# A change to a kernel

A Trainium2 kernel in raw Bass. Each change is traced through the code before it is run; then its result is given, and at the end why.

## The inputs

From the reference program:

~~~python
D_MODEL = 1024
BATCH = 1
SEQ = 256
DEPTH = 2
N_MIXERS = 4
GRID_W = 64
CONV_K = 5
NORM_EPS = 1e-6
GDN_HEADS = 8
GDN_DK = 128
GDN_DV = 128
GDN_CHUNK = 64
GDN_QK = GDN_HEADS * GDN_DK
GDN_V = GDN_HEADS * GDN_DV
GDN_CONV_CH = 2 * GDN_QK + GDN_V
GDN_IN = GDN_CONV_CH + GDN_V + 4 * GDN_HEADS
SSD_INNER = 2 * D_MODEL
SSD_HEADDIM = 64
SSD_HEADS = SSD_INNER // SSD_HEADDIM
SSD_GROUPS = 4
SSD_STATE = 128
SSD_CHUNK = 64
SSD_BC = SSD_GROUPS * SSD_STATE
SSD_CONV_CH = SSD_INNER + 2 * SSD_BC
SSD_IN = SSD_INNER + SSD_CONV_CH + 2 * SSD_HEADS
SWA_HEADS = 16
SWA_KV_HEADS = 4
SWA_HEADDIM = 64
SWA_WINDOW = 128
SWA_IN = (SWA_HEADS + 2 * SWA_KV_HEADS) * SWA_HEADDIM
SWA_OUT = SWA_HEADS * SWA_HEADDIM
ROPE_THETA = 10000.0
NA_HEADS = 16
NA_HEADDIM = 64
NA_ROWS = 8
NA_COLS = 16
NA_WIDTH = NA_HEADS * NA_HEADDIM
NA_IN = 3 * NA_WIDTH
PEER_HEADS = 8
PEER_NKEYS = 128
PEER_EXPERTS = PEER_NKEYS * PEER_NKEYS
PEER_QDIM = 256
PEER_HALF = PEER_QDIM // 2
PEER_TOPK = 16
~~~

The reference program's inputs, by name, type and shape:

~~~text
x: float32 [1, 256, 1024]
norm_mix: float32 [2, 1024]
norm_ffn: float32 [2, 1024]
norm_final: float32 [1024]
gdn_w_in: float32 [1, 1024, 4128]
gdn_conv: float32 [1, 5, 3072]
gdn_a_log: float32 [1, 2, 8]
gdn_dt_bias: float32 [1, 2, 8]
gdn_norm: float32 [1, 128]
gdn_w_out: float32 [1, 1024, 1024]
ssd_w_in: float32 [1, 1024, 5184]
ssd_conv: float32 [1, 5, 3072]
ssd_conv_b: float32 [1, 3072]
ssd_a_log: float32 [1, 2, 32]
ssd_dt_bias: float32 [1, 2, 32]
ssd_d: float32 [1, 32]
ssd_norm: float32 [1, 2048]
ssd_w_out: float32 [1, 2048, 1024]
swa_w_in: float32 [0, 1024, 1536]
swa_sink: float32 [0, 16]
swa_w_out: float32 [0, 1024, 1024]
na_w_in: float32 [0, 1024, 3072]
na_rpb: float32 [0, 16, 15, 31]
na_w_out: float32 [0, 1024, 1024]
peer_w_q: float32 [2, 1024, 2048]
peer_keys: float32 [2, 8, 2, 128, 128]
peer_u: float32 [2, 16384, 1024]
peer_v: float32 [2, 16384, 1024]
~~~

## The kernel

This version passes the check below. Parts that the changes do not touch are left out, as marked.

~~~python
from contextlib import ExitStack
import numpy as np
import concourse.bass as bass
from concourse import mybir
F32 = mybir.dt.float32
F32R = mybir.dt.float32r
U32 = mybir.dt.uint32
ALU = mybir.AluOpType
ACT = mybir.ActivationFunctionType
AX = mybir.AxisListType
P = 128
D = 1024
KD = D // P
T = 256
NT = T // P
EPS = 1e-6
# ... lines 17 to 44 left out
def weight_stream(a):
    order = []
    for hf in range(2):
        order += [(("gz", hf, k), a["gdn_z"][hf, k]) for k in range(KD // 2)]
    order += [(("gq", m), a["gdn_qkv"][m]) for m in range(GC)]
    order += [(("go", k), a["gdn_out"][k]) for k in range(GH)]
    tables = []
    def peer(lyr):
        run = [(("pq", lyr, m), a["peer_wq"][lyr, m]) for m in range(HP)]
        tables.append(len(order) + len(run))
        return run + [None] * (2 * P)
    order += peer(0)
    order += [(("sx", m), a["ssd_xbc"][m]) for m in range(SC)]
    for nb in range(SG):
        order += [(("sz", nb, k), a["ssd_z"][nb, k]) for k in range(KD // 2)]
    order += [(("so", k), a["ssd_out"][k]) for k in range(SX)]
    order += peer(1)
    return order, {o[0]: n for n, o in enumerate(order) if o is not None}, tables
def hybrid_encoder(nc, a, out):
    order, at, tables = weight_stream(a)
    ctx = ExitStack()
    with ctx:
# ... lines 67 to 71 left out
        def cutter(tensor, size):
            at_column = [0]
            def take(*shape, dt=None):
                n = int(np.prod(shape))
                v = tensor[:, at_column[0]:at_column[0] + n]
                at_column[0] += n
                assert at_column[0] <= size, at_column
                if dt is not None:
                    v = v.bitcast(dt)
                if len(shape) > 1:
                    names = "abcd"[:len(shape)]
                    v = v.rearrange(f"p ({' '.join(names)}) -> p {' '.join(names)}", **dict(zip(names, shape)))
                return v
            take.at = at_column
            return take
        def system(direction, head, chunk):
            return (direction * GH + head) * NT + chunk
        def flat(v, names):
            return v.rearrange(f"p {names} -> p ({names})")
        x_sb = sb("x_sb", [P, NT, D])
        hT = [sb("hT_" + s, [P, KD, T], F32R) for s in ("hi", "lo")]
        ring = sb("ring", [P, RING, D])
        w_part = [sb("w_" + s, [P, SPLIT, D // 2], F32R) for s in ("hi", "lo")]
        p_ag = [sb("p_ag_" + s, [P, 2, T], F32R) for s in ("hi", "lo")]
        const = sb("const", [P, C_ALL, P])
        arena = sb("arena", [P, P * T])
        work = sb("work", [P, 2304])
        small = sb("small", [P, 1660])
        h_tok = arena[:, 14336:14336 + NT * D].rearrange("p (t d) -> p t d", t=NT)
        h_junk = arena[:, 18432:18432 + D]
        last_gain = ring[:, 0, :]
        ident = const[:, C_EYE, :]
        upper = const[:, C_UPI, :]
        lower = const[:, C_LOI, :]
        ones = const[:, C_ONE, :]
# ... lines 107 to 113 stand in the diff
        g_conv = tiny(GC, TAPS)
        g_bias, g_alog, g_nega = (tiny(2 * GH) for _ in range(3))
        g_z, g_mx, g_ab, g_g, g_beta, g_gc, g_gt, g_wx, g_eg, g_egq = (g_tiny(NT, 2 * GH) for _ in range(10))
        take = cutter(work, 2304)
        levels = take((LEVELS + 1) * P // 2).bitcast(mybir.dt.float16).rearrange("p (l d) -> p l d", d=P)
        g_wg = take(KD, 4 * GH)
        g_gain = take(1, P)
        take = cutter(arena, P * T)
        g_feat = take(GC, T)
        g_tok = take(NT, GC, P)
        g_siluz = take(NT, D)
        g_AT = take(GSYS, P)
        g_T = take(GSYS, P)
        g_TT = take(GSYS, P)
        g_Y = take(GSYS, P)
        spare = take(2048)
        g_acc = flat(g_Y, "s d")[:, 0:4 * T].rearrange("p (s w) -> p s w", s=4)
        g_E = g_feat[:, 2 * GH:3 * GH, :]
        g_tmp = g_Y[:, 0:16, :]
        g_PTb = spare.rearrange("p (h c d) -> p h c d", h=GH, c=NT)
        g_mask = g_tok[:, 0, 0:GH, :]
        g_AP = g_AT[:, 0:GPAIR, :]
        g_Af = g_AT[:, GPAIR:2 * GPAIR, :]
        g_X = g_T[:, 0:GPAIR, :]
        g_XT = g_T[:, GPAIR:2 * GPAIR, :]
        g_YM = g_Y[:, 0:GPAIR, :]
        def solved(d, h, c):
            return g_TT[:, 2 * (h * NT + c) + 1 - d, :]
        def newest(level, first, count=1):
            b = 1 << level
            v = g_TT[:, 2 * first:2 * (first + count), :]
            pairs = [[2 * P, count]] if count > 1 else []
# ... lines 146 to 156 left out
        s_conv = tiny(SC, TAPS)
        s_cbias = tiny(SC)
        s_wg = work[:, 0:KD * 2 * SH].rearrange("p (k c) -> p k c", k=KD)
        s_bias, s_alog, s_nega, s_D = tiny(2 * SH), tiny(2 * SH), tiny(2 * SH), tiny(SH)
        s_dt, s_da, s_ac, s_nac = (tiny(NT, 2 * SH) for _ in range(4))
        over_g = cutter(g_scratch, 512)
        s_z, s_mx, s_ab = (over_g(NT, 2 * SH) for _ in range(3))
        s_ss, s_ms, s_root, s_inv, s_new, s_rstd = (tiny(NT, SG) for _ in range(6))
# ... lines 165 to 194 left out
        p_live_end = take.at[0]
# ... lines 196 to 209 left out
        hi_ready, lo_ready = sem("hi_ready"), sem("lo_ready")
        half_used = sem("half_used")
        dve_chain = sem("dve_chain")
        n_sq, n_mean, n_rooted, n_h, n_hTps, n_hT = (sem("n_" + s) for s in (
            "squares", "mean", "root", "h", "hT_psum", "hT"))
        row_hi, row_lo, picks, n_hTlo, oT_lo, keys_loaded, s_wg_loaded = sem("row_hi"), sem("row_lo"), sem("picks"), sem("n_hT_lo"), sem("oT_lo"), sem("keys_loaded"), sem("s_wg_loaded")
        x_added = sem("x_added")
# ... lines 217 to 228 left out
        def _(sp):
            sp.dma_start(x_sb[:, :, :], a["x"]).then_inc(x_loaded, 16)
            def load_unit(n):
                if n >= RING:
                    sp.wait_ge(lo_ready, 2 * (n - RING + 1))
                sp.dma_start(ring[:, n % RING, :], order[n][1]).then_inc(landed[n % RING], 16)
            def load_tables(lyr):
                n0 = tables[lyr]
                U, V = a["peer_u"][lyr], a["peer_v"][lyr]
                def one(k, table, i, it=0, tiles=0):
                    sp.wait_ge(lo_ready, it * 8 + 2 * (n0 + k - RING + 1))
                    src = table[bass.ds(it * tiles + i, 1)].rearrange("a p c -> p (a c)") if tiles else table[i]
                    sp.dma_start(ring[:, (n0 + k) % RING, :], src).then_inc(landed[(n0 + k) % RING], 16)
                for base, table in ((0, U), (P, V)):
                    with sp.Fori(0, P // 4) as it:
                        for q in range(4):
                            one(base + q, table, q, it, 4)
            n = 0
            while n < len(order):
                if order[n] is None:
                    load_tables(0 if n == tables[0] else 1)
                    n += 2 * P
                else:
                    load_unit(n)
                    n += 1
            sp.wait_ge(half_used, 2 * len(order))
            sp.dma_start(last_gain, a["norm_final"].partition_broadcast(P)).then_inc(last_gain_loaded, 16)
            sp.wait_ge(SEM["finished"], 1)
            sp.dma_start(out, x_sb[:, :, :]).then_inc(SEM["stored"], 16)
            sp.wait_ge(SEM["stored"], 16)
        @block.tensor
        def _(pe):
            def mm(o, w, r, first=True, last=True):
                return pe.matmul(o, w, r, start=first, stop=last)
            def part_mm(o, w, r, first, last):
                mm(o, w(0), r(0), first, False)
                mm(o, w(0), r(1), False, False)
                return mm(o, w(1), r(0), False, last)
            def half(n, hf, it=0, step=0):
# ... lines 268 to 275 stand in the diff
                            last = pe.transpose(PS[b][:, (2 * kk + t) * P:(2 * kk + t + 1) * P],
                                                h_tok[:, t, k * P:(k + 1) * P], ident)
                    last.then_inc(n_hTps, 1)
            def await_h(fresh, k):
                if fresh is not None:
                    pe.wait_ge(n_hTlo, KD * fresh + k + 1)
            def by_token(name, bank, fresh=None):
                for q in range(KD // 2):
                    for kk in range(2):
                        k = 2 * q + kk
                        s = half(at[(*name, q)], kk)
                        await_h(fresh, k)
                        for t in range(NT):
                            last = part_mm(PS[bank + t][:, :], lambda p: hT[p][:, k, t * P:(t + 1) * P],
                                           lambda p: w_part[p][:, s, :], k == 0, k == KD - 1)
                        last.then_inc(half_used, 1)
            def columns(o, n, it=0, step=0, fresh=None):
                for hf in range(2):
                    s = half(n, hf, it, step)
                    for kk in range(KD // 2):
                        k = KD // 2 * hf + kk
                        await_h(fresh, k)
                        last = part_mm(o, lambda p: w_part[p][:, s, kk * P:(kk + 1) * P],
                                       lambda p: hT[p][:, k, :], k == 0, k == KD - 1)
                    last.then_inc(half_used, 1)
            def rows_of(n, src, first, last_one, it=0, step=0):
                for hf in range(2):
                    s = half(n, hf, it, step)
                    for t in range(NT):
                        last = part_mm(PS[4 + 2 * t + hf][:, :], lambda p: src(p, t),
                                       lambda p: w_part[p][:, s, :], first, last_one)
                    last.then_inc(half_used, 1)
            def by_channel(name, bank, fresh=None):
                columns(PS[bank][:, 0:T], at[name], fresh=fresh)
            def out_row(name, k, tiles):
                rows_of(at[(name, k)], lambda p, t: hT[p][:, k % KD, t * P:(t + 1) * P], k == 0, k == tiles - 1)
# ... lines 312 to 318 left out
            def gdn():
                for hf in range(2):
                    by_token(("gz", hf), 4 + 2 * hf, None if hf else 0)
# ... lines 322 to 467 left out
                for k in range(GH):
                    out_row("go", k, GH)
            def ssd():
# ... lines 471 to 485 left out
                def decay_sums():
                    pe.wait_ge(SEM["s_da"], 1)
                    f, r = slice(0, SH), slice(SH, 2 * SH)
# ... lines 489 to 500 left out
                for m in range(SC):
                    if m >= CONV_BANKS:
                        pe.wait_ge(SEM["s_conved"], m - CONV_BANKS + 1)
                    by_channel(("sx", m), m % CONV_BANKS)
# ... lines 505 to 527 left out
                def y_head(h):
# ... lines 529 to 532 left out
                    o = slice(h % SR * SP_, (h % SR + 1) * SP_)
# ... lines 534 to 538 left out
                def gate_half(h):
# ... lines 540 to 543 left out
                    s = half(at[("sz", nb, q)], kk)
# ... lines 545 to 547 left out
                    last.then_inc(half_used, 1)
# ... lines 549 to 569 left out
                for k in range(SX):
                    if k % 2 == 0:
                        pe.wait_ge(oT_lo, 4 + k // 2 + 1)
                    out_row("so", k, SX)
                    if k % 2 and k // 2 + 4 < SX // 2:
                        turn_y(k // 2 + 4)
            def route(lyr):
                for m in range(HP):
                    if m >= 2:
                        pe.wait_ge(SEM["p_q"], HP * lyr + m - 1)
                    by_channel(("pq", lyr, m), 4 + m % 2, None if m else 2 * lyr + 1)
# ... lines 581 to 597 left out
            def experts(lyr):
                n0 = tables[lyr]
# ... lines 600 to 635 left out
                    values(lyr, i, n1 + i, first=i == 0)
                with pe.Fori(0, P // 4 - 2) as it:
                    for i in range(4, 8):
                        values(lyr, i, n1 + i, it, 4)
                for i in range(P - 4, P):
                    values(lyr, i, n1 + i, last_one=i == P - 1)
            pe.wait_ge(const_loaded, 32)
            turn_h(0)
            gdn()
            turn_h(1)
            route(0)
            experts(0)
            turn_h(2)
            ssd()
            turn_h(3)
            route(1)
            experts(1)
        @block.vector
        def _(dve):
            chain = [0]
            def link(ins):
                chain[0] += 1
                ins.then_inc(dve_chain, 1)
                dve.wait_ge(dve_chain, chain[0])
            def wide(v, n):
                return v.rearrange("p (a o) -> p a o", o=1).to_broadcast([v.shape[0], v.shape[1], n])
            def rows(v, n):
                return v.rearrange("p (o c) -> p o c", o=1).to_broadcast([v.shape[0], n, v.shape[1]])
            def polish(ms, root, inv, new, rstd, signal=None):
                link(dve.reciprocal(inv, root))
                link(dve.tensor_tensor(new, inv, inv, ALU.mult))
                link(dve.tensor_tensor(new, new, ms, ALU.mult))
# ... lines 668 to 681 stand in the diff
                    dve.scalar_tensor_tensor(hT[1][:, k, :], PS[k // 2][:, (k % 2) * T:(k % 2 + 1) * T], norm_w[:, i, k:k + 1],
                                             hT[0][:, k, :].bitcast(F32), ALU.mult, ALU.subtract).then_inc(n_hTlo, 1)
            def rest_of_rows(i, heads):
                dve.wait_ge(row_hi, i + 1)
                dve.tensor_tensor(row[1][0:heads, :], PS[7][0:heads, :], row[0][0:heads, :].bitcast(F32),
                                  ALU.subtract).then_inc(row_lo, 1)
            def rest_of_oT(base, gi):
                dve.wait_ge(oT_ready, base + gi + 1)
                b = gi % 4
                dve.tensor_tensor(hT[1][:, 2 * b:2 * b + 2, :], PS[b][:, :].rearrange("p (e t) -> p e t", e=2),
                                  hT[0][:, 2 * b:2 * b + 2, :].bitcast(F32), ALU.subtract).then_inc(oT_lo, 1)
            def rest_of_unit(n, it=0, step=0):
                for hf in range(2):
                    rest_of_half(n, hf, it, step)
            def rest_of_half(n, hf, it=0, step=0):
                dve.wait_ge(hi_ready, it * step + (2 * n + hf + 1))
                s = (2 * n + hf) % SPLIT
# ... lines 699 to 707 stand in the diff
                dve.wait_ge(centred, m + 1)
                bank = PS[m % CONV_BANKS]
                for j in (0, 1, 3, 4):
                    s = j - TAPS // 2
                    lo, hi = max(0, -s), T - max(0, s)
                    o = acc[:, m % 4, lo:hi]
                    ins = dve.scalar_tensor_tensor(o, bank[:, lo + s:hi + s], taps[:, m, j:j + 1], o, ALU.mult, ALU.add)
                    if j < TAPS - 1:
                        link(ins)
                    else:
                        ins.then_inc(conved, 1)
            def gdn():
                dve.wait_ge(SEM["g_gate_ps"], 1)
                dve.wait_ge(small_loaded, 16 * N_SMALL)
                logits = PS[3][:, 0:64].rearrange("p (t c) -> p t c", t=NT)
                link(dve.tensor_tensor(g_z, logits[:, :, 0:16], rows(g_bias, NT), ALU.add))
                link(dve.tensor_scalar(g_mx, g_z, 0.0, None, ALU.max))
                dve.scalar_tensor_tensor(g_ab, g_mx, -2.0, g_z, ALU.mult, ALU.add).then_inc(SEM["g_gateb"], 1)
                dve.wait_ge(SEM["g_gact"], 1)
                link(dve.tensor_tensor(g_z, g_mx, g_ab, ALU.add))
                dve.scalar_tensor_tensor(g_g, g_z, -1.0, rows(g_nega, NT), ALU.mult, ALU.mult).then_inc(SEM["g_gg"], 1)
                def tok_copy(gi):
                    dve.wait_ge(SEM["g_tokps"], gi + 1)
                    dve.tensor_copy(g_tok[:, :, 2 * gi:2 * gi + 2, :],
                                    PS[4 + gi % 3][:, :].rearrange("p (t e d) -> p t e d", t=NT, e=2)
                                    ).then_inc(SEM["g_toksb"], 1)
                for m in range(GC):
                    conv(m, g_acc, g_conv, SEM["g_centred"], SEM["g_conved"])
                    if m >= 5 and m % 2:
                        tok_copy((m - 5) // 2)
                    if m == 8:
                        dve.wait_ge(SEM["g_cum"], 1)
                        link(dve.tensor_copy(flat(g_gc, "t c"), PS[3][:, 0:32]))
                        dve.tensor_tensor(flat(g_gt, "t c"), PS[3][:, 32:64], flat(g_gc, "t c"), ALU.subtract).then_inc(SEM["g_cumsb"], 1)
# ... lines 742 to 745 left out
                dve.tensor_scalar(g_ms, g_ss, 1.0, EPS, ALU.mult, ALU.add).then_inc(SEM["g_mean"], 1)
                dve.wait_ge(SEM["g_root"], 1)
                polish(g_ms, g_root, g_inv, g_new, g_rstd)
# ... lines 749 to 754 left out
                link(dve.tensor_scalar(g_egq, g_eg, P ** -0.5, None, ALU.mult))
                def decay(h):
                    dve.wait_ge(SEM["g_bc"], h + 1)
                    tmp = g_tmp[:, 2 * (h % 2):2 * (h % 2) + 2, :]
                    for c in range(NT):
                        lo = slice(c * P, (c + 1) * P)
                        dve.tensor_scalar(g_E[:, h, lo], PS[h % 2][:, lo], g_gc[:, c, h:h + 1], 0.0, ALU.subtract, ALU.min)
                        last = dve.tensor_scalar(tmp[:, c, :], PS[h % 2][:, T + c * P:T + (c + 1) * P],
                                                 g_gc[:, c, GH + h:GH + h + 1], 0.0, ALU.subtract, ALU.min)
                    last.then_inc(SEM["g_dexp"], 1)
                    dve.wait_ge(SEM["g_dexp"], h + 1)
                    dve.tensor_tensor(g_E[:, h, :], g_E[:, h, :], flat(tmp, "c d"), ALU.add).then_inc(SEM["g_logE"], 1)
                def system_rows(h):
# ... lines 768 to 779 left out
                    if h % 2:
                        s = slice(4 * (h // 2), 4 * (h // 2) + 4)
# ... lines 782 to 794 left out
                def extend(n):
# ... lines 796 to 804 left out
                    if level in (0, LEVELS - 1):
                        last = dve.tensor_tensor(v, v, change, ALU.subtract)
                    else:
                        for e in range(2):
                            last = dve.tensor_tensor(v[:, :, :, e, :], v[:, :, :, e, :], change[:, :, :, e, :], ALU.subtract)
# ... lines 810 to 829 left out
                for q4 in range(4):
# ... lines 831 to 834 left out
                    link(dve.tensor_tensor(vp, bank(q4), quad(g_eg, q4, c), ALU.mult))
                    dve.tensor_tensor(vp, g_tok[:, c, 2 * GH + h0:2 * GH + h0 + 4, :], vp, ALU.subtract).then_inc(SEM["g_v1"], 1)
# ... lines 837 to 844 left out
                for t in range(NT):
                    for b in (2 * t, 2 * t + 1):
                        dve.wait_ge(SEM["g_Ops"], b + 1)
                        q = (1 - t) * GH + 4 * (b % 2)
                        dve.tensor_tensor(g_o[:, 4 * b:4 * b + 4, :], bank(4 + b), g_inter[:, q:q + 4, :], ALU.add).then_inc(SEM["g_O"], 1)
                    s = slice(t * GH, (t + 1) * GH)
                    dve.wait_ge(SEM["g_osum"], t + 1)
                    dve.tensor_scalar(ms[:, s], ss[:, s], 1.0 / P, EPS, ALU.mult, ALU.add).then_inc(SEM["g_omean"], 1)
                    dve.wait_ge(SEM["g_oroot"], t + 1)
                    polish(ms[:, s], root[:, s], inv[:, s], new[:, s], rstd[:, s])
                    link(dve.tensor_tensor(g_o[:, s, :], g_o[:, s, :], wide(rstd[:, s], P), ALU.mult))
# ... lines 856 to 861 left out
                residual(at[("go", GH - 1)])
            def ssd():
                dve.wait_ge(SEM["s_gate_ps"], 1)
                logits = PS[3][:, 0:128].rearrange("p (t c) -> p t c", t=NT)
                link(dve.tensor_tensor(s_z, logits, rows(s_bias, NT), ALU.add))
                link(dve.tensor_scalar(s_mx, s_z, 0.0, None, ALU.max))
                dve.scalar_tensor_tensor(s_ab, s_mx, -2.0, s_z, ALU.mult, ALU.add).then_inc(SEM["s_gateb"], 1)
                dve.wait_ge(SEM["s_gact"], 1)
                link(dve.tensor_tensor(s_dt, s_mx, s_ab, ALU.add))
# ... lines 871 to 875 left out
                for m in range(SC):
# ... lines 877 to 879 left out
                    if m == 8:
                        dve.wait_ge(SEM["s_cum"], 1)
                        link(dve.tensor_copy(flat(s_ac, "t c"), PS[3][:, 0:128]))
# ... lines 883 to 894 left out
                def decay(h):
# ... lines 896 to 898 left out
                    for st in range(NT):
                        for d in range(2):
                            last = dve.tensor_scalar(s_E[:, h % 2, st, d, :], PS[h % 2][:, d * T + st * P:d * T + (st + 1) * P],
                                                     s_ac[:, st, d * SH + h:d * SH + h + 1], 0.0, ALU.subtract, ALU.min)
# ... lines 903 to 914 left out
                def group_out(g):
                    for lt in range(NT):
                        dve.wait_ge(SEM["s_yps"], SR * (g + 1))
                        v = slice(g * 512, (g + 1) * 512)
                        if lt == 0:
                            dve.wait_ge(SEM["s_skip"], SR * (g + 1))
                        dve.tensor_tensor(s_y[:, lt, v], PS[2 + 2 * (g % 2) + lt][:, :], s_skip[:, lt, v], ALU.add).then_inc(SEM["s_y"], 1)
                def gate_rest(h):
                    rest_of_half(at[("sz", 0, 0)] + h // 2 + 2, h % 2)
                dve.wait_ge(lo_ready, 2 * at[("sz", 0, 2)])
# ... lines 925 to 940 left out
                dve.tensor_scalar(s_ms, s_ss, 1.0 / 512, EPS, ALU.mult, ALU.add).then_inc(SEM["s_mean"], 1)
                dve.wait_ge(SEM["s_root"], 1)
                polish(s_ms, s_root, s_inv, s_new, s_rstd)
# ... lines 944 to 951 left out
                residual(at[("so", SX - 1)])
            def top16(rows4):
# ... lines 954 to 957 left out
                link(all_four(lambda v, top, idx: dve.max(top[:, 0:8], v)))
                all_four(lambda v, top, idx: dve.max_index(idx[:, 0:8], top[:, 0:8], v))
                link(all_four(lambda v, top, idx: dve.match_replace(v, top[:, 0:8], v, NEG)))
                link(all_four(lambda v, top, idx: dve.max(top[:, 8:16], v)))
                return all_four(lambda v, top, idx: dve.max_index(idx[:, 8:16], top[:, 8:16], v))
            def route(lyr):
# ... lines 964 to 968 left out
                link(last)
                link(dve.tensor_copy(flat(p_idxf, "t h k"), flat(p_idx, "t h k")))
# ... lines 971 to 974 left out
                for t in range(NT):
                    hs = slice(t * PH, (t + 1) * PH)
                    link(dve.tensor_tensor(p_cand[:, hs, :].rearrange("p h (a b) -> p h a b", a=TOPK),
                                           first[:, hs].to_broadcast(grid), second[:, hs].to_broadcast(grid), ALU.add))
                for r0 in range(0, NT * PH, 4):
                    last = top16([(p_cand[:, r, :], p_best[:, r, :], p_pos[:, r, :]) for r in range(r0, r0 + 4)])
                link(last)
                dve.tensor_tensor(p_gate, p_best, p_best[:, :, 0:1].to_broadcast([P, NT * PH, TOPK]),
                                  ALU.subtract).then_inc(SEM["p_ex"], 1)
                link(dve.tensor_scalar(p_ab[:, 0], p_pos, 4, None, ALU.logical_shift_right))
                link(dve.tensor_scalar(p_ab[:, 1], p_pos, 15, None, ALU.bitwise_and))
                link(dve.tensor_copy(flat(p_abf, "e h k"), flat(p_ab, "e h k")))
# ... lines 987 to 990 left out
                for e in range(2):
                    place = p_abf[:, e].rearrange("p h (k o) -> p h k o", o=1)
                    link(dve.tensor_tensor(hot, place.to_broadcast(full), lane.to_broadcast(full), ALU.is_equal))
                    names = idx[:, :, e, :].rearrange("p h (o k) -> p h o k", o=1)
                    link(dve.tensor_tensor(hot, hot, names.to_broadcast(full), ALU.mult))
                    link(dve.tensor_reduce(p_key[:, e], hot, AX.X, ALU.add))
                dve.wait_ge(SEM["p_exd"], lyr + 1)
                link(dve.tensor_reduce(p_sum, p_gate, AX.X, ALU.add))
                link(dve.reciprocal(p_rsum, p_sum))
# ... lines 1000 to 1048 left out
            def experts(lyr):
                n0 = tables[lyr]
# ... lines 1051 to 1054 left out
                def parts(i, it=0, tiles=0):
                    if tiles or i >= 2:
                        dve.wait_ge(half_used, it * 8 + 2 * (n1 + i - 1))
                    v = flat(p_map[:, bass.ds(it * tiles + i, 1), :], "i t") if tiles else p_map[:, i, :]
                    link_in_loop(dve.tensor_copy(p_ag[0][:, i % 2, :], v), it, tiles, P * lyr + i)
                    dve.tensor_tensor(p_ag[1][:, i % 2, :], v, p_ag[0][:, i % 2, :].bitcast(F32),
                                      ALU.subtract).then_inc(SEM["p_ag"], 1)
                dve.wait_ge(SEM["p_mul"], 64 * (lyr + 1))
                parts(0)
                parts(1)
                for i in range(EARLY + T // 4, P):
                    dve.wait_ge(SEM["p_gelu"], P * lyr + i + 1)
                    dve.tensor_tensor(p_map[:, i, :], p_act[:, i % 2, :], p_map[:, i, :], ALU.mult).then_inc(SEM["p_gated"], 1)
                dve.wait_ge(SEM["p_gated"], (P - EARLY) * (lyr + 1))
                dve.wait_ge(lo_ready, 2 * (n1 + 2))
                with dve.Fori(0, P // 4 - 1) as it:
                    for i in range(4):
                        rest_of_unit(n1 + i + 2, it, 8)
                        parts(i + 2, it, 4)
                for i in range(P - 4, P - 2):
                    rest_of_unit(n1 + i + 2)
                    parts(i + 2)
                residual(n3 - 1)
            dve.wait_ge(x_loaded, 16)
            norm(0)
            gdn()
            norm(1)
            route(0)
            experts(0)
            norm(2)
            ssd()
            norm(3)
# ... lines 1087 to 1092 stand in the diff
            ins.then_inc(SEM["finished"], 1)
        @block.scalar
        def _(act):
            def copy(o, i, scale=1.0):
                return act.activation(o, i, ACT.Copy, scale=scale)
            def split_half(n, hf, it=0, step=0):
                if n >= len(order):
                    return
                if hf == 0:
                    act.wait_ge(landed[n % RING], it * (step * 16 // (2 * RING)) + 16 * (n // RING + 1))
                if 2 * n + hf >= SPLIT:
                    act.wait_ge(half_used, it * step + (2 * n + hf + 1 - SPLIT))
                copy(w_part[0][:, (2 * n + hf) % SPLIT, :], ring[:, n % RING, hf * 512:(hf + 1) * 512]).then_inc(hi_ready, 1)
            def split(n, it=0, step=0):
# ... lines 1107 to 1119 stand in the diff
                if i == 0:
                    act.wait_ge(x_loaded, 16)
                norm_squares(i)
                if i == 0:
                    split(0)
                    split(1)
                    act.wait_ge(const_loaded, 32)
                for k in range(KD):
                    act.wait_ge(n_hTps, 4 * i + k // 2 + 1)
                    copy(hT[0][:, k, :], PS[k // 2][:, (k % 2) * T:(k % 2 + 1) * T], norm_w[:, i, k:k + 1]).then_inc(n_hT, 1)
            def rows_out(heads):
                copy(row[0][0:heads, :], PS[7][0:heads, :]).then_inc(row_hi, 1)
                copy(pick, const[0:SH, C_EYE, 0:SH]).then_inc(picks, 1)
            def softplus_tail(ab, exps, n):
                act.activation(ab, ab, ACT.Exp).then_inc(exps, 1)
                act.wait_ge(exps, n)
                return act.activation(ab, ab, ACT.Ln, bias=1.0)
            def gdn():
                for hf in range(2):
                    for q in range(KD // 2):
                        split(at[("gz", hf, q)] + 2)
                    act.wait_ge(half_used, 2 * (at[("gz", hf, 3)] + 1))
                    for t in range(NT):
                        act.activation(g_siluz[:, t, hf * 512:(hf + 1) * 512], PS[4 + 2 * hf + t][:, :], ACT.Silu).then_inc(SEM["g_zs"], 1)
                copy(g_TT, const[:, C_EYE:C_EYE + 1, :].to_broadcast([P, GSYS, P])).then_inc(SEM["g_eye"], 1)
                act.wait_ge(small_loaded, 16 * N_SMALL)
                act.wait_ge(SEM["g_gateb"], 1)
                act.activation(g_beta, PS[3][:, 0:64].rearrange("p (t c) -> p t c", t=NT)[:, :, 16:32], ACT.Sigmoid).then_inc(SEM["g_betas"], 1)
                act.activation(g_nega, g_alog, ACT.Exp)
                softplus_tail(g_ab, SEM["g_gexp"], 1).then_inc(SEM["g_gact"], 1)
                def silu(m):
                    act.wait_ge(SEM["g_conved"], m + 1)
                    act.activation(g_feat[:, m, :], g_acc[:, m % 4, :], ACT.Silu).then_inc(SEM["g_silued"], 1)
                for m in range(GC):
                    split_half(at[("gq", m)] + 2, 0)
                    act.wait_ge(half_used, 2 * (at[("gq", m)] + 1))
                    copy(g_acc[:, m % 4, :], PS[m % CONV_BANKS][:, 0:T], g_conv[:, m, 2:3]).then_inc(SEM["g_centred"], 1)
                    split_half(at[("gq", m)] + 2, 1)
                    if m:
                        silu(m - 1)
                    if m >= 7 and m % 2 and (m - 7) // 2 < GH:
# ... lines 1161 to 1164 left out
                        for t in range(NT):
                            for e in range(2):
                                last = act.activation(h_junk[:, (2 * t + e) * P:(2 * t + e + 1) * P], g_tok[:, t, 2 * gi + e, :],
                                                      ACT.Square, accum_out=g_ss[:, t, 2 * gi + e:2 * gi + e + 1])
# ... lines 1169 to 1175 left out
                act.activation(g_root, g_ms, ACT.Sqrt).then_inc(SEM["g_root"], 1)
# ... lines 1177 to 1203 left out
                for t in range(NT):
                    for s in range(t * GH, (t + 1) * GH):
                        if s % 4 == 0:
                            act.wait_ge(SEM["g_O"], s // 4 + 1)
                        last = act.activation(g_sq[:, s, :], g_o[:, s, :], ACT.Square, accum_out=g_ss[:, 0, s:s + 1])
                    last.then_inc(SEM["g_osum"], 1)
                    act.wait_ge(SEM["g_omean"], t + 1)
                    s = slice(t * GH, (t + 1) * GH)
                    act.activation(g_root[:, 0, s], g_ms[:, 0, s], ACT.Sqrt).then_inc(SEM["g_oroot"], 1)
# ... lines 1213 to 1215 left out
                for k in range(GH):
                    split(at[("go", k)] + 2)
            def ssd():
# ... lines 1219 to 1224 left out
                for m in range(SC):
                    split_half(at[("sx", m)] + 2, 0)
                    act.wait_ge(half_used, 2 * (at[("sx", m)] + 1))
                    copy(s_acc[:, m % 4, :], PS[m % CONV_BANKS][:, 0:T], s_conv[:, m, 2:3]).then_inc(SEM["s_centred"], 1)
                    split_half(at[("sx", m)] + 2, 1)
# ... lines 1230 to 1236 left out
                def group_gate(g):
                    act.wait_ge(half_used, 2 * (at[("sz", g, 3)] + 1))
                    for t in range(NT):
                        act.activation(s_siluz[:, t, g * 512:(g + 1) * 512], PS[6 + t][:, :], ACT.Silu).then_inc(SEM["s_zs"], 1)
                def group_squares(g):
                    for t in range(NT):
                        act.wait_ge(SEM["s_yg"], 2 * g + t + 1)
                        act.activation(s_junk, s_y[:, t, g * 512:(g + 1) * 512], ACT.Square,
                                       accum_out=s_ss[:, t, g:g + 1]).then_inc(SEM["s_ss"], 1)
                        act.wait_ge(SEM["s_ss"], 2 * g + t + 1)
                for h in range(SH):
# ... lines 1248 to 1255 left out
                    o = slice(h * SP_, (h + 1) * SP_)
                    copy(s_skip[:, :, o], s_tok[:, :, o], s_D[:, h:h + 1]).then_inc(SEM["s_skip"], 1)
                    split_half(at[("sz", 0, 0)] + h // 2 + 2, h % 2)
# ... lines 1259 to 1262 left out
                act.activation(n_idle, n_root, ACT.Sqrt)
                group_squares(SG - 1)
                act.wait_ge(SEM["s_mean"], 1)
                act.activation(s_root, s_ms, ACT.Sqrt).then_inc(SEM["s_root"], 1)
# ... lines 1267 to 1272 left out
                for k in range(SX):
                    split(at[("so", k)] + 2)
                    if k % 2 and k // 2 + 4 < SX // 2:
                        y_out(k // 2 + 4)
            def route(lyr):
                for m in range(HP):
                    split_half(at[("pq", lyr, m)] + 2, 0)
                    act.wait_ge(half_used, 2 * (at[("pq", lyr, m)] + 1))
                    copy(p_qT[:, m, :], PS[4 + m % 2][:, 0:T]).then_inc(SEM["p_q"], 1)
                    split_half(at[("pq", lyr, m)] + 2, 1)
# ... lines 1283 to 1286 left out
            def experts(lyr):
                n0 = tables[lyr]
                n1 = n0 + P
                def early(i, it=0, tiles=0):
                    split_half(n0 + i + 2, 0, it, 8)
                    act.wait_ge(half_used, it * 8 + 2 * (n0 + i + 1))
# ... lines 1293 to 1295 left out
                def late(i, it=0):
                    split_half(n0 + i + 2, 0, it, 8)
                    act.wait_ge(half_used, it * 8 + 2 * (n0 + i + 1))
# ... lines 1299 to 1311 left out
                def weighed_rows(it, q, first=False):
# ... lines 1313 to 1319 left out
                    for e in range(2):
                        tok = bass.ds(it * 16 + (4 * q + 2 + e), 1)
                        row = p_A[:, 4 * (q % 2) + 2 + e, :]
                        act.activation(row, row, ACT.Relu, bias=p_T[:, 2, tok], scale=p_minus[:, tok]).then_inc(SEM["p_hotS"], 1)
# ... lines 1324 to 1345 left out
            act.dma_start(norm_w, a["norms"]).then_inc(const_loaded, 16)
            norm(0)
            gdn()
            norm(1)
            route(0)
            experts(0)
            norm(2)
            ssd()
            norm(3)
            route(1)
            experts(1)
            norm_squares(4)
        @block.gpsimd
        def _(pool):
            def rows(v, n):
                return v.rearrange("p (o c) -> p o c", o=1).to_broadcast([v.shape[0], n, v.shape[1]])
            def wide(v, n):
                return v.rearrange("p (a o) -> p a o", o=1).to_broadcast([v.shape[0], v.shape[1], n])
            loads = [(levels, a["levels"]), (g_conv, a["gdn_conv"]), (g_wg, a["gdn_gates"]),
                     (g_bias, a["gdn_dt_bias"].partition_broadcast(P)), (g_alog, a["gdn_a_log"].partition_broadcast(P)),
                     (g_gain[:, 0, :], a["gdn_norm"].partition_broadcast(P)),
                     (s_conv, a["ssd_conv"]), (s_cbias, a["ssd_conv_b"]),
                     (s_bias, a["ssd_dt_bias"].partition_broadcast(P)), (s_alog, a["ssd_a_log"].partition_broadcast(P)),
                     (s_D, a["ssd_d"].partition_broadcast(P))]
            assert len(loads) == N_SMALL
            for o, i in loads:
                pool.dma_start(o, i).then_inc(small_loaded, 16)
            def rest_of_unit(n, it=0, step=0):
                for hf in range(2):
                    pool.wait_ge(hi_ready, it * step + (2 * n + hf + 1))
                    s = (2 * n + hf) % SPLIT
                    pool.tensor_tensor(w_part[1][:, s, :], ring[:, n % RING, hf * 512:(hf + 1) * 512],
                                       w_part[0][:, s, :].bitcast(F32), ALU.subtract).then_inc(lo_ready, 1)
            def rest_of_units(first, end):
# ... lines 1380 to 1386 stand in the diff
            def load_keys(lyr):
                pool.wait_ge(x_added, 8 * lyr + 4)
                pool.dma_start(p_kT, a["peer_kT"][lyr]).then_inc(keys_loaded, 16)
            rest_of_units(0, at[("go", 2)])
            pool.wait_ge(small_loaded, 16 * N_SMALL)
            pool.wait_ge(SEM["g_zs"], 4)
            for t in range(NT):
                v = g_siluz[:, t, :].rearrange("p (h d) -> p h d", h=GH)
                pool.tensor_tensor(v, v, rows(g_gain[:, 0, :], GH), ALU.mult).then_inc(SEM["g_gz"], 1)
            for b in range(GB):
                pool.wait_ge(SEM["g_A"], b + 1)
                if b >= 2:
                    pool.wait_ge(SEM["g_TT"], b - 1)
                pool.tensor_tensor(g_mask[:, 4 * (b % 2):4 * (b % 2) + 4, :], g_AP[:, 4 * b:4 * b + 4, :],
                                   rows(levels[:, 0, :], 4), ALU.mult).then_inc(SEM["g_mask"], 1)
            pool.wait_ge(SEM["g_TT"], GB)
            pool.wait_ge(SEM["g_QE"], GH)
            QE = g_E.rearrange("p h (c i) -> p h c i", c=NT)
            for c in range(NT):
                pool.tensor_tensor(g_tok[:, c, 0:GH, :], QE[:, :, c, :], rows(upper, GH), ALU.mult).then_inc(SEM["g_P"], 1)
                pool.tensor_tensor(g_PTb[:, :, c, :], QE[:, :, c, :], rows(lower, GH), ALU.mult).then_inc(SEM["g_P"], 1)
            pool.wait_ge(SEM["g_U0"], 1)
            for q4 in range(4):
# ... lines 1410 to 1422 stand in the diff
                pool.wait_ge(SEM["s_e"], h + 1)
                if h >= 2:
                    pool.wait_ge(SEM["s_yps"], h - 1)
                off = s_M[:, h % 2, :, 2, :]
                pool.tensor_tensor(off, s_CB[:, h // SR, :, 2, :], s_E[:, h % 2, :, 2, :], ALU.mult).then_inc(SEM["s_off"], 1)
                pool.wait_ge(SEM["s_off"], h + 1)
                dt = flat(s_dt, "t c")[:, h:h + 3 * SH + 1:3 * SH]
                pool.tensor_tensor(off, off, wide(dt, P), ALU.mult)
                pool.wait_ge(SEM["s_mv"], h + 1)
                m = s_M[:, h % 2]
                pool.tensor_tensor(m[:, :, 0, :], m[:, :, 0, :], m[:, :, 1, :], ALU.add).then_inc(SEM["s_m"], 1)
                if h > SR and h % SR == 4:
                    g = h // SR - 1
                    for t in range(NT):
                        pool.wait_ge(SEM["s_zs"], 2 * g + t + 1)
                        pool.wait_ge(SEM["s_y"], 2 * g + t + 1)
# ... lines 1439 to 1445 stand in the diff
    c = np.ascontiguousarray
    def by_token(w):
        n = w.shape[1] // 512
        return c(w.reshape(KD // 2, 2, P, n, 512).transpose(3, 0, 2, 1, 4).reshape(n, KD // 2, P, D))
    def by_channel(w):
        n = w.shape[1] // P
        return c(w.reshape(KD, P, n, P).transpose(2, 1, 0, 3).reshape(n, P, D))
    def gates(w):
        return c(w.reshape(KD, P, -1).transpose(1, 0, 2))
    def taps(w):
        return c(w.reshape(TAPS, -1, P).transpose(2, 1, 0))
    masks, levels = host_constants()
    g, s = i["gdn_w_in"][0], i["ssd_w_in"][0]
    qkv, ch = GC * P, SC * P
    return {
        "x": c(i["x"][0].reshape(NT, P, D).transpose(1, 0, 2)),
        "const": masks, "levels": levels.astype(np.float16),
        "norms": c(np.stack([i["norm_mix"][0], i["norm_ffn"][0], i["norm_mix"][1], i["norm_ffn"][1]])
                   .reshape(4, KD, P).transpose(2, 0, 1)),
        "norm_final": i["norm_final"],
        "gdn_qkv": by_channel(g[:, :qkv]), "gdn_z": by_token(g[:, qkv:qkv + D]), "gdn_gates": gates(g[:, qkv + D:]),
        "gdn_conv": taps(i["gdn_conv"][0]), "gdn_a_log": c(i["gdn_a_log"][0].reshape(-1)),
        "gdn_dt_bias": c(i["gdn_dt_bias"][0].reshape(-1)), "gdn_norm": c(i["gdn_norm"][0]),
        "gdn_out": c(i["gdn_w_out"][0].reshape(GH, P, D)),
        "ssd_z": by_token(s[:, :SI]), "ssd_xbc": by_channel(s[:, SI:SI + ch]), "ssd_gates": gates(s[:, SI + ch:]),
        "ssd_conv": taps(i["ssd_conv"][0]), "ssd_conv_b": c(i["ssd_conv_b"][0].reshape(SC, P).T),
        "ssd_a_log": c(i["ssd_a_log"][0].reshape(-1)), "ssd_dt_bias": c(i["ssd_dt_bias"][0].reshape(-1)),
        "ssd_d": c(i["ssd_d"][0]), "ssd_norm": c(i["ssd_norm"][0]), "ssd_out": c(i["ssd_w_out"][0].reshape(SX, P, D)),
        "peer_wq": np.stack([by_channel(i["peer_w_q"][n]) for n in range(2)]),
        "peer_kT": c(i["peer_keys"].reshape(2, HP, P, P).transpose(0, 3, 1, 2)),
        "peer_u": c(i["peer_u"].reshape(2, P, P, KD, P).transpose(0, 1, 4, 3, 2).reshape(2, P, P, D)),
        "peer_v": c(i["peer_v"].reshape(2, P, P, D)),
    }
def kernel(**inputs):
# ... lines 1480 to 1485 left out
    out = nc.dram_tensor("out", (P, NT, D), F32, kind="ExternalOutput").ap()
# ... lines 1487 to 1489 left out
    return np.ascontiguousarray(got.transpose(1, 0, 2)).reshape(1, T, D)
~~~

## The check

Each version is built for the chip and then run in the instruction-level simulator with its race detector on. The run must end, and the outputs must be finite and agree with the reference within bounds. A version can fail by a data race, a semaphore race, a deadlock, NaN or inf, wrong values, a read of memory that it has not written, or a refusal by the build. The simulator fills memory that was never written with NaN and refuses most reads of bytes that still belong to an earlier tile. The race detector takes semaphore waits and drains, with what follows from them, as order. Queue order serves between TensorE's matmuls and transposes, except in the row-tile case below; on another engine it does not order a compute instruction's write after an earlier compute instruction's read, whatever the distance. It also counts as data races, when nothing orders them, two engines on one PSUM bank and 32-partition quadrant, reads included; two matmuls from different row tiles of one tiling mode into one bank and quadrant; and two Pool instructions in which different Q7 cores both read or both write the same 16 partitions, the cores being counted from each operand's start partition. A wait on an engine's compute instruction covers its earlier compute instructions. Most reads of SBUF or PSUM bytes last written under another tensor's name are refused, padding included.

## Change 1, to the kernel above

~~~diff
--- before.py
+++ after.py
@@ -107,7 +107,8 @@
         iota = const[:, C_IOTA, :]
         tiny = cutter(small, 1660)
         norm_w = tiny(4, KD)
-        n_ss, n_ms, n_root, n_inv, n_new, n_rstd, n_idle = (tiny(NT) for _ in range(7))
+        n_ss = tiny(2, NT)
+        n_ms, n_root, n_inv, n_new, n_rstd, n_idle = (tiny(NT) for _ in range(6))
         g_scratch = tiny(512)
         g_tiny = cutter(g_scratch, 512)
         g_ss, g_ms, g_root, g_inv, g_new, g_rstd = (g_tiny(NT, 2 * GH) for _ in range(6))
@@ -268,8 +269,8 @@
                 pe.wait_ge(lo_ready, it * step + (2 * n + hf + 1))
                 return (2 * n + hf) % SPLIT
             def turn_h(i):
-                pe.wait_ge(n_h, 2 * (i + 1))
                 for b in range(4):
+                    pe.wait_ge(n_h, 8 * i + 2 * (b + 1))
                     for kk in range(2):
                         for t in range(NT):
                             k = 2 * b + kk
@@ -668,14 +669,20 @@
                 link(dve.tensor_scalar(new, new, -0.5, 1.5, ALU.mult, ALU.add))
                 link(dve.tensor_tensor(rstd, inv, new, ALU.mult))
             def norm_stats(i):
-                dve.wait_ge(n_sq, 2 * (i + 1))
-                dve.tensor_scalar(n_ms, n_ss, 1.0 / D, EPS, ALU.mult, ALU.add).then_inc(n_mean, 1)
+                dve.wait_ge(n_sq, 2 * NT * (i + 1))
+                dve.scalar_tensor_tensor(n_ms, n_ss[:, 0], EPS, n_ss[:, 1], ALU.add, ALU.add).then_inc(n_mean, 1)
+                dve.wait_ge(n_mean, i + 1)
+                link(dve.reciprocal(n_inv, n_ms))
                 dve.wait_ge(n_rooted, i + 1)
-                polish(n_ms, n_root, n_inv, n_new, n_rstd)
+                link(dve.tensor_tensor(n_inv, n_inv, n_root, ALU.mult))
+                link(dve.tensor_tensor(n_new, n_inv, n_root, ALU.mult))
+                link(dve.scalar_tensor_tensor(n_rstd, n_new, 3.0, n_inv, ALU.subtract, ALU.mult))
             def norm(i):
                 norm_stats(i)
-                for t in range(NT):
-                    dve.tensor_scalar(h_tok[:, t, :], x_sb[:, t, :], n_rstd[:, t:t + 1], None, ALU.mult).then_inc(n_h, 1)
+                for b in range(4):
+                    for t in range(NT):
+                        c = slice(2 * b * P, 2 * (b + 1) * P)
+                        dve.tensor_scalar(h_tok[:, t, c], x_sb[:, t, c], n_rstd[:, t:t + 1], -0.5, ALU.mult, ALU.mult).then_inc(n_h, 1)
                 for k in range(KD):
                     if k % 2 == 0:
                         dve.wait_ge(n_hT, KD * i + k + 2)
@@ -699,9 +706,9 @@
                 dve.tensor_tensor(w_part[1][:, s, :], ring[:, n % RING, hf * 512:(hf + 1) * 512],
                                   w_part[0][:, s, :].bitcast(F32), ALU.subtract).then_inc(lo_ready, 1)
             def residual(last_unit):
-                dve.wait_ge(half_used, 2 * (last_unit + 1))
-                for t in range(NT):
-                    for hf in range(2):
+                for hf in range(2):
+                    dve.wait_ge(half_used, 2 * last_unit + hf + 1)
+                    for t in range(NT):
                         v = x_sb[:, t, hf * 512:(hf + 1) * 512]
                         dve.tensor_tensor(v, PS[4 + 2 * t + hf][:, :], v, ALU.add).then_inc(x_added, 1)
             def conv(m, acc, taps, centred, conved):
@@ -1087,6 +1094,7 @@
             route(1)
             experts(1)
             norm_stats(4)
+            link(dve.tensor_scalar(n_rstd, n_rstd, -0.5, None, ALU.mult))
             dve.wait_ge(last_gain_loaded, 16)
             for t in range(NT):
                 ins = dve.scalar_tensor_tensor(x_sb[:, t, :], x_sb[:, t, :], n_rstd[:, t:t + 1], last_gain, ALU.mult, ALU.mult)
@@ -1107,13 +1115,16 @@
                 for hf in range(2):
                     split_half(n, hf, it, step)
             def norm_squares(i):
-                if i:
-                    act.activation(n_idle, n_root, ACT.Sqrt)
-                for t in range(NT):
-                    if i:
-                        act.wait_ge(x_added, 4 * i - 2 + 2 * t)
-                    act.activation(h_junk, x_sb[:, t, :], ACT.Square, accum_out=n_ss[:, t:t + 1]).then_inc(n_sq, 1)
-                    act.wait_ge(n_sq, 2 * i + t + 1)
+                act.activation(n_idle, norm_w[:, 0, 0:NT], ACT.Sqrt)
+                for hf in range(2):
+                    for t in range(NT):
+                        if i:
+                            act.wait_ge(x_added, 4 * (i - 1) + 2 * hf + t + 1)
+                        part = 2 * hf + t
+                        act.activation(h_junk[:, (part % 2) * 512:(part % 2 + 1) * 512], x_sb[:, t, hf * 512:(hf + 1) * 512], ACT.Square,
+                                       scale=D ** -0.5, accum_out=n_ss[:, hf, t:t + 1]).then_inc(n_sq, 1)
+                        if part >= 1:
+                            act.wait_ge(n_sq, 4 * i + part)
                 act.wait_ge(n_mean, i + 1)
                 act.activation(n_root, n_ms, ACT.Sqrt).then_inc(n_rooted, 1)
             def norm(i):
@@ -1380,7 +1391,7 @@
                 for n in range(first, end):
                     rest_of_unit(n)
             def early_experts(lyr, start):
-                rest_of_units(start, tables[lyr] + 2)
+                rest_of_units(start + 2, tables[lyr] + 2)
                 with pool.Fori(0, P // 4) as it:
                     for q in range(4):
                         rest_of_unit(tables[lyr] + 2 + q, it, 8)
@@ -1410,13 +1421,14 @@
                 d, h0 = q4 // 2, 4 * (q4 % 2)
                 pool.tensor_tensor(g_kS[:, 4 * q4:4 * q4 + 4, :], g_tok[:, d, GH + h0:GH + h0 + 4, :],
                                    wide(g_wx[:, d, d * GH + h0:d * GH + h0 + 4], P), ALU.mult).then_inc(SEM["g_kS"], 1)
-            rest_of_units(at[("go", 2)], at[("pq", 0, 0)])
+            rest_of_units(at[("go", 2)], at[("pq", 0, 0)] + 2)
             load_keys(0)
             early_experts(0, at[("pq", 0, 0)])
+            pool.wait_ge(lo_ready, 2 * at[("sx", 0)])
+            rest_of_units(at[("sx", 0)], at[("sx", 2)])
             pool.wait_ge(x_added, 8)
             pool.dma_start(s_wg, a["ssd_gates"]).then_inc(s_wg_loaded, 16)
-            pool.wait_ge(lo_ready, 2 * at[("sx", 0)])
-            rest_of_units(at[("sx", 0)], at[("sz", 0, 2)])
+            rest_of_units(at[("sx", 2)], at[("sz", 0, 2)])
             pool.wait_ge(SEM["s_silued"], SC)
             pool.dma_start(s_gain, a["ssd_norm"].partition_broadcast(P)).then_inc(gain_loaded, 16)
             for h in range(SH):
@@ -1439,7 +1451,7 @@
                         v = s_y[:, t, g * 512:(g + 1) * 512]
                         pool.tensor_tensor(v, v, s_siluz[:, t, g * 512:(g + 1) * 512], ALU.mult).then_inc(SEM["s_yg"], 1)
             pool.wait_ge(lo_ready, 2 * at[("so", 2)])
-            rest_of_units(at[("so", 2)], at[("pq", 1, 0)])
+            rest_of_units(at[("so", 2)], at[("pq", 1, 0)] + 2)
             load_keys(1)
             early_experts(1, at[("pq", 1, 0)])
 def layout(i):
~~~

### Trace

1. Hunks in order.
 - Tiles: `n_ss` becomes `[P, 2, NT]`, two floats more in `small`.
 - `turn_h`: the `n_h` wait moves inside the bank loop (PS 0 to 3).
 - `norm_stats`/`norm`: new mean, reciprocal taken before the root, rstd scaled by -2, `h_tok` written in eight pieces.
 - `residual`: half-major, with `half_used` waited per half; PS 4 to 7, `x_added`.
 - Final norm: an extra multiply by -0.5 on `n_rstd`.
 - `norm_squares`: the idle Sqrt now runs for every i and reads `norm_w`; four Squares into `n_ss` and `h_junk`.
 - Pool: the lo parts of two units move ahead of `load_keys` and the `s_wg` load; `early_experts` starts two units later.

2. Space in `small`, printed floats: `norm_w` 32, the n group 4+12=16, scratch 512, `g_conv` 120, three biases 48, `s_conv` 120, `s_cbias` 24, the s constants 64·3+32=224, four tables of 128 = 512, six of 8 = 48. The sum is 1656, against 1660. The views from `over_g` and `g_tiny` lie inside the scratch. Lines 165 to 194 are left out and might cut more, so the printed lines show a fit with 4 floats to spare and no further claim is possible.

3. `turn_h`: DVE increments `n_h` per (b, t), 8 for each norm. PE waits `8 * i + 2 * (b + 1)`: i=0 b=0 waits 2, i=0 b=3 waits 8, i=3 b=3 waits 32. Bank b transposes k=2b and 2b+1, which are columns 256b to 256b+255, exactly `slice(2 * b * P, 2 * (b + 1) * P)`. Both t pieces are covered by the count. Closed.

4. Mean and root arithmetic. Square with `scale=D ** -0.5` sums x²/D over each half, and `(n_ss[:,0] + EPS) + n_ss[:,1]` is the mean square plus EPS. Then y = root/ms, new = y·root = root²/ms, which is ms·y², and rstd = (new − 3)·y. Newton's result is y(3 − ms·y²)/2, so the −0.5 applied in `norm` and at the end restores it. Each dependent DVE step goes through `link`, or for `n_ms` through `dve.wait_ge(n_mean, i + 1)`. `n_root` is read after `n_rooted`. Values agree.

5. `n_sq` counts: 4 per norm; DVE waits `2 * NT * (i + 1)`, i.e. 4, 8, ..., 20. In ACT, part 1 is followed by a wait for 4i+1, part 2 by 4i+2, part 3 by 4i+3. Does part 2 overwrite junk half 0 while part 0 still writes? The wait after part 1 shows part 0 complete. Part 3 reuses half 1 after the wait for 4i+2, which covers part 1. Rewriting `n_ss` in the next norm follows `act.wait_ge(n_mean, i + 1)`, so DVE's earlier read is over. Closed.

6. `residual`: `rows_of` finishes half 0 into PS 4 and 6 and then half 1 into PS 5 and 7, incrementing `half_used` after each. For hf=0 DVE waits `2 * last_unit + 1` and reads `PS[4]`, `PS[6]`; PE may then be writing PS 5 and 7, other banks. For hf=1 the count is `2 * last_unit + 2`. Adds go out in order (hf, t), and ACT waits `4 * (i - 1) + 2 * hf + t + 1`: for i=1 that is 1, 2, 3, 4, matching the slice squared. i=4, last part, waits 16. `values` is left out, but its half order is not needed for the fault below. No bank conflict is visible.

7. Pool moves. `rest_of_units(at[("go", 2)], at[("pq", 0, 0)] + 2)` waits on `hi_ready` for pq 0 and 1, which ACT emits through `split(at[("go", k)] + 2)` at k=6 and 7. Those splits need their own unit's `landed`, and `half_used` from units already served. `early_experts` then starts at `start + 2`, so no unit is done twice or skipped. For `sx` 0 and 1, `wait_ge(lo_ready, 2 * at[("sx", 0)])` precedes, so DVE's units are counted first; the remaining units run from `sx` 2. The hi halves for them come from ACT's expert code, partly left out. The `s_wg` load keeps its `x_added` wait of 8. No cycle shows.

8. `norm_squares` at i=0. New first line: `act.activation(n_idle, norm_w[:, 0, 0:NT], ACT.Sqrt)`. Shapes `[P, 2]` to `[P, 2]` are legal. Who has written `norm_w`, and what orders it? The writer is `act.dma_start(norm_w, a["norms"]).then_inc(const_loaded, 16)`, immediately ahead of `norm(0)` on ACT. In `norm(0)` ACT executes `act.wait_ge(x_loaded, 16)`, then `norm_squares(0)`, and only afterwards, following two splits, `act.wait_ge(const_loaded, 32)`.

9. Can `x_loaded` stand in? It is raised by SP's DMA of `x_sb`, a different transfer on a different queue. The Trainium skill's DMA page says that only the full semaphore count means that a transfer's data landed, and that nothing orders DMAs across engines. Issuing the DMA from ACT does not help either: issue is not completion. No other printed wait lies between the DMA and the Sqrt. Before the change this line was guarded by `if i:` and read `n_root`, so the read is new. For i≥1 ACT has already passed `const_loaded` 32, and the read is safe.

10. Which symptom first? The DMA write of `norm_w` and ACT's read of it are unordered on every schedule. `x_sb` is 1 MiB and `norm_w` only 16 KiB, so the gain will probably have landed by the time `x_loaded` opens; an actual read of unwritten bytes is then less likely than the detector's report. The value itself goes to `n_idle`, which no printed line reads, so the final output would not show it.

11. Ranking: the unordered `norm_w` read at the very start is certain; the space margin of step 2 is only possible. Other steps closed. The forecast is a data race between the `norm_w` load and the first idle Sqrt, with a never-written read as the runner-up.

Verdict before the run: it fails with a data race (chance of passing: 5 in 100).

### Result

The version read memory that it had not written, or went out of bounds.

~~~text
RuntimeError: Attempt to read data for sbuf tensor small (id: 17) accessed memory that's uninitialized
~~~

## Trying a fix

Steps 8 and 9 found it: the message's tensor `small` holds `norm_w`, read by the idle Sqrt at i=0 ahead of `const_loaded`. The "uninitialized" report is step 10's less likely symptom. The id 17 is the tensor's own number. The repair moves that wait ahead of `norm_squares`.

~~~diff
--- before.py
+++ after.py
@@ -1131,9 +1131,9 @@
                 if i == 0:
                     act.wait_ge(x_loaded, 16)
+                    act.wait_ge(const_loaded, 32)
                 norm_squares(i)
                 if i == 0:
                     split(0)
                     split(1)
-                    act.wait_ge(const_loaded, 32)
                 for k in range(KD):
                     act.wait_ge(n_hTps, 4 * i + k // 2 + 1)
~~~

Waiting for 32 takes the full counts of both loads on `const_loaded`, so `norm_w` has landed before the Sqrt reads it, and later readers stay covered. No new count or space is used. A circular wait is unlikely, since the printed load precedes the wait and the other one probably waits for nothing. The remaining risk is a fault in the half-wise residual or in the Pool order that this early stop hid. Chance of passing: 83 in 100.

The patched version passed the check.

The run confirms that awaiting `const_loaded` before the first idle Sqrt cures the fault; the patched version was not run on a chip. The table warm-up at i=0 stays. Given up is an overlap: the Squares of norm 0, `split(0)` and `split(1)` now wait for both constant loads too. That the other load waits for nothing was a guess at left-out lines, and the run, which ended, bears it out only so far.

## Why change 1 failed

The deciding rule is the Trainium skill's DMA page: only the full count shows that a transfer's data landed; here `x_loaded`, of a different transfer on a different queue, could not stand in. The refusal of unwritten bytes is the check's own rule.

Before the change `if i:` kept the idle Sqrt out of norm 0, and from i=1 its operand `n_root` had been written by ACT's own Sqrt of the norm before.

On a chip the race is real, but its value goes to `n_idle`, which no printed line reads, so the output would likely be unharmed (not run).

The trace in hindsight. Steps 8 and 9 found the true fault. Step 10 spoiled the label. It argued from size that `norm_w`, 16 KiB, "will probably have landed" before `x_sb`, 1 MiB, and so ranked the detector's report first. That is a timing assumption between two transfers on different queues, the very order step 9 had just refused to assume.

The printed code shows a first write to `norm_w` by a DMA issued directly before `norm(0)`, with nothing earlier in those bytes. So an early read meets memory never written, which the check refuses at once. The size comparison could not rule that out; a tiny transfer still pays the roughly fixed cost of about 2 µs.

Step 11's "certain" was right for the missing order, but its runner-up is what the run met. The 4-float margin of step 2 is unchanged in the patched version, which passed.

To carry over. When an instruction, even a warm-up whose result is unused, is given a new operand or runs earlier than before, find who first writes those bytes. If a DMA does, see that its semaphore is awaited before the read, at a count that takes in its full increment; on a semaphore shared with another load in flight at the same time, as here, that is the full count of both. If it is the first write, weigh a never-written read before a race, and do not guess which of two DMAs lands first from their sizes.
